# Move the sigmoid finish of the attention gates from VectorE to ScalarE, once per head chunk

A Trainium2 kernel in raw Bass, reviewed for correctness before it was run.

## The reference

~~~python
import jax, jax.numpy as jnp
from jax import lax
import numpy as np
D_MODEL = 1024
BATCH = 1
SEQ = 256
DEPTH = 2
MOBA_HEADS = 8
HEAD_DIM = D_MODEL // MOBA_HEADS
ROT_DIM = HEAD_DIM // 4
ROPE_THETA = 500000.0
MOBA_BLOCK = 256
MOBA_TOPK = 3
MOBA_Q_CHUNK = 32
DSA_HEADS = 8
DSA_KV_HEADS = 2
DSA_TOPK_MAX = 256
DSA_Q_CHUNK = 128
IDX_HEADS = 8
IDX_DIM = 64
IDX_ROT_DIM = IDX_DIM // 4
D_FF = -(-8 * D_MODEL // (3 * 256)) * 256
MOBA_W = MOBA_HEADS * HEAD_DIM
DSA_QW = DSA_HEADS * HEAD_DIM
DSA_KVW = DSA_KV_HEADS * HEAD_DIM
IDX_QW = IDX_HEADS * IDX_DIM
IN_SIZES = (MOBA_W, MOBA_W, MOBA_W, DSA_QW, DSA_KVW, DSA_KVW, IDX_QW, IDX_DIM, IDX_HEADS, D_MODEL, D_MODEL)
N_IN = 3 * MOBA_W + DSA_QW + 2 * DSA_KVW + IDX_QW + IDX_DIM + IDX_HEADS + 2 * D_MODEL
N_MOD = 6
NORM_EPS = 1e-6
NEG_INF = -1e30
kernel_name = "hybrid_moba_dsa_gated_block"
def _rmsnorm(x, g):
    xf = x.astype(jnp.float32)
    y = xf * lax.rsqrt(jnp.mean(xf * xf, axis=-1, keepdims=True) + NORM_EPS)
    return (y * g.astype(jnp.float32)).astype(x.dtype)
def _partial_rope(x, pos, rot_dim):
    half = rot_dim // 2
    inv_freq = ROPE_THETA ** (-jnp.arange(half, dtype=jnp.float32) * 2.0 / rot_dim)
    ang = pos.astype(jnp.float32)[..., None] * inv_freq
    cos = jnp.cos(ang)[:, :, None, :]
    sin = jnp.sin(ang)[:, :, None, :]
    xf = x.astype(jnp.float32)
    x1 = xf[..., :half]
    x2 = xf[..., half:rot_dim]
    out = jnp.concatenate([x1 * cos - x2 * sin, x2 * cos + x1 * sin, xf[..., rot_dim:]], axis=-1)
    return out.astype(x.dtype)
def _moba_attention(q, k, v):
    bsz, seq, nh, dh = q.shape
    nb = -(-seq // MOBA_BLOCK)
    n_sel = min(MOBA_TOPK, nb)
    pad = nb * MOBA_BLOCK - seq
    kp = jnp.pad(k, ((0, 0), (0, pad), (0, 0), (0, 0)))
    vp = jnp.pad(v, ((0, 0), (0, pad), (0, 0), (0, 0)))
    kbh = kp.reshape(bsz, nb, MOBA_BLOCK, nh, dh).transpose(0, 3, 1, 2, 4)
    vbh = vp.reshape(bsz, nb, MOBA_BLOCK, nh, dh).transpose(0, 3, 1, 2, 4)
    kmean = jnp.mean(kbh.astype(jnp.float32), axis=3)
    n_chunks = seq // MOBA_Q_CHUNK
    qc = q.reshape(bsz, n_chunks, MOBA_Q_CHUNK, nh, dh).swapaxes(0, 1)
    bi = jnp.arange(bsz)[:, None, None, None]
    hi = jnp.arange(nh)[None, None, :, None]
    blk_ids = jnp.arange(nb)
    scale = dh ** -0.5
    def one_chunk(args):
        ci, qb = args
        start = ci * MOBA_Q_CHUNK
        q_pos = start + jnp.arange(MOBA_Q_CHUNK)
        own = start // MOBA_BLOCK
        gate = jnp.einsum('bqhd,bhnd->bqhn', qb.astype(jnp.float32), kmean)
        gate = jnp.where(blk_ids < own, gate, NEG_INF)
        _, sel = lax.top_k(gate, n_sel)
        sel_ok = sel < own
        k_sel = kbh[bi, hi, sel]
        v_sel = vbh[bi, hi, sel]
        k_own = lax.dynamic_slice_in_dim(kp, own * MOBA_BLOCK, MOBA_BLOCK, axis=1)
        v_own = lax.dynamic_slice_in_dim(vp, own * MOBA_BLOCK, MOBA_BLOCK, axis=1)
        own_pos = own * MOBA_BLOCK + jnp.arange(MOBA_BLOCK)
        causal = own_pos[None, :] <= q_pos[:, None]
        s_sel = jnp.einsum('bqhd,bqhjkd->bqhjk', qb, k_sel).astype(jnp.float32) * scale
        s_sel = jnp.where(sel_ok[..., None], s_sel, NEG_INF)
        s_sel = s_sel.reshape(bsz, MOBA_Q_CHUNK, nh, n_sel * MOBA_BLOCK)
        s_own = jnp.einsum('bqhd,bkhd->bqhk', qb, k_own).astype(jnp.float32) * scale
        s_own = jnp.where(causal[None, :, None, :], s_own, NEG_INF)
        p = jax.nn.softmax(jnp.concatenate([s_sel, s_own], axis=-1), axis=-1).astype(v.dtype)
        p_sel = p[..., :n_sel * MOBA_BLOCK].reshape(bsz, MOBA_Q_CHUNK, nh, n_sel, MOBA_BLOCK)
        p_own = p[..., n_sel * MOBA_BLOCK:]
        return (jnp.einsum('bqhjk,bqhjkd->bqhd', p_sel, v_sel)
                + jnp.einsum('bqhk,bkhd->bqhd', p_own, v_own))
    out = lax.map(one_chunk, (jnp.arange(n_chunks), qc))
    return out.swapaxes(0, 1).reshape(bsz, seq, nh * dh)
def _dsa_attention(q, k, v, qi, ki, wi):
    bsz, seq, nq, dh = q.shape
    nkv = k.shape[2]
    grp = nq // nkv
    n_top = min(DSA_TOPK_MAX, seq // 4)
    n_chunks = seq // DSA_Q_CHUNK
    qc = q.reshape(bsz, n_chunks, DSA_Q_CHUNK, nq, dh).swapaxes(0, 1)
    qic = qi.reshape(bsz, n_chunks, DSA_Q_CHUNK, IDX_HEADS, IDX_DIM).swapaxes(0, 1)
    wic = wi.reshape(bsz, n_chunks, DSA_Q_CHUNK, IDX_HEADS).swapaxes(0, 1)
    kif = ki.astype(jnp.float32)
    key_pos = jnp.arange(seq)
    bi = jnp.arange(bsz)[:, None, None]
    scale = dh ** -0.5
    idx_scale = IDX_DIM ** -0.5
    def one_chunk(args):
        ci, qb, qib, wib = args
        q_pos = ci * DSA_Q_CHUNK + jnp.arange(DSA_Q_CHUNK)
        logits = jnp.einsum('bqhd,bsd->bqhs', qib.astype(jnp.float32), kif) * idx_scale
        score = jnp.einsum('bqh,bqhs->bqs', wib.astype(jnp.float32), jax.nn.relu(logits))
        score = jnp.where(key_pos[None, None, :] <= q_pos[None, :, None], score, NEG_INF)
        _, idx = lax.top_k(score, n_top)
        valid = idx <= q_pos[None, :, None]
        k_sel = k[bi, idx]
        v_sel = v[bi, idx]
        qg = qb.reshape(bsz, DSA_Q_CHUNK, nkv, grp, dh)
        s = jnp.einsum('bqgrd,bqkgd->bqgrk', qg, k_sel).astype(jnp.float32) * scale
        s = jnp.where(valid[:, :, None, None, :], s, NEG_INF)
        p = jax.nn.softmax(s, axis=-1).astype(v.dtype)
        o = jnp.einsum('bqgrk,bqkgd->bqgrd', p, v_sel)
        return o.reshape(bsz, DSA_Q_CHUNK, nq, dh)
    out = lax.map(one_chunk, (jnp.arange(n_chunks), qc, qic, wic))
    return out.swapaxes(0, 1).reshape(bsz, seq, nq * dh)
def _layer(x, c, positions, w_ada, b_ada, g_pre_mix, g_post_mix, w_in, w_out,
           g_pre_ffn, g_post_ffn, w_gate, w_up, w_down):
    bsz, seq, _ = x.shape
    mod = jax.nn.silu(c) @ w_ada + b_ada
    sh1, sc1, gt1, sh2, sc2, gt2 = [m[:, None, :] for m in jnp.split(mod, N_MOD, axis=-1)]
    h = _rmsnorm(x, g_pre_mix) * (1.0 + sc1) + sh1
    proj = h @ w_in
    cuts = [int(v) for v in np.cumsum(IN_SIZES)[:-1]]
    (qa, ka, va, qb, kb, vb, qi, ki, wi, ga, gb) = jnp.split(proj, cuts, axis=-1)
    qa = _partial_rope(qa.reshape(bsz, seq, MOBA_HEADS, HEAD_DIM), positions, ROT_DIM)
    ka = _partial_rope(ka.reshape(bsz, seq, MOBA_HEADS, HEAD_DIM), positions, ROT_DIM)
    va = va.reshape(bsz, seq, MOBA_HEADS, HEAD_DIM)
    qb = _partial_rope(qb.reshape(bsz, seq, DSA_HEADS, HEAD_DIM), positions, ROT_DIM)
    kb = _partial_rope(kb.reshape(bsz, seq, DSA_KV_HEADS, HEAD_DIM), positions, ROT_DIM)
    vb = vb.reshape(bsz, seq, DSA_KV_HEADS, HEAD_DIM)
    qi = _partial_rope(qi.reshape(bsz, seq, IDX_HEADS, IDX_DIM), positions, IDX_ROT_DIM)
    ki = _partial_rope(ki[:, :, None, :], positions, IDX_ROT_DIM)[:, :, 0, :]
    wi = wi * (IDX_HEADS ** -0.5)
    y_a = _moba_attention(qa, ka, va)
    y_b = _dsa_attention(qb, kb, vb, qi, ki, wi)
    mixed = jax.nn.sigmoid(ga) * y_a + jax.nn.sigmoid(gb) * y_b
    x = x + gt1 * _rmsnorm(mixed @ w_out, g_post_mix)
    h = _rmsnorm(x, g_pre_ffn) * (1.0 + sc2) + sh2
    f = (jax.nn.silu(h @ w_gate) * (h @ w_up)) @ w_down
    return x + gt2 * _rmsnorm(f, g_post_ffn)
def setup_inputs(seed: int = 0) -> dict:
    key = jax.random.key(seed)
    ks = jax.random.split(key, 16)
    f32 = jnp.float32
    x = jax.random.normal(ks[0], (BATCH, SEQ, D_MODEL), f32)
    c = jax.random.normal(ks[1], (BATCH, D_MODEL), f32)
    offset = jax.random.randint(ks[2], (BATCH, 1), 0, 4096, dtype=jnp.int32)
    positions = (offset + jnp.arange(SEQ, dtype=jnp.int32)[None, :]).astype(jnp.int32)
    def nrm(k, shape, fan_in):
        return jax.random.normal(k, shape, f32) * (fan_in ** -0.5)
    def gain(k):
        return 1.0 + 0.05 * jax.random.normal(k, (DEPTH, D_MODEL), f32)
    return {
        "x": x,
        "c": c,
        "positions": positions,
        "w_ada": nrm(ks[3], (DEPTH, D_MODEL, N_MOD * D_MODEL), D_MODEL),
        "b_ada": 0.01 * jax.random.normal(ks[4], (DEPTH, N_MOD * D_MODEL), f32),
        "g_pre_mix": gain(ks[5]),
        "g_post_mix": gain(ks[6]),
        "w_in": nrm(ks[7], (DEPTH, D_MODEL, N_IN), D_MODEL),
        "w_out": nrm(ks[8], (DEPTH, D_MODEL, D_MODEL), D_MODEL),
        "g_pre_ffn": gain(ks[9]),
        "g_post_ffn": gain(ks[10]),
        "w_gate": nrm(ks[11], (DEPTH, D_MODEL, D_FF), D_MODEL),
        "w_up": nrm(ks[12], (DEPTH, D_MODEL, D_FF), D_MODEL),
        "w_down": nrm(ks[13], (DEPTH, D_FF, D_MODEL), D_FF),
    }
def reference(x, c, positions, w_ada, b_ada, g_pre_mix, g_post_mix, w_in, w_out,
              g_pre_ffn, g_post_ffn, w_gate, w_up, w_down):
    for l in range(DEPTH):
        x = _layer(x, c, positions, w_ada[l], b_ada[l], g_pre_mix[l], g_post_mix[l],
                   w_in[l], w_out[l], g_pre_ffn[l], g_post_ffn[l],
                   w_gate[l], w_up[l], w_down[l])
    return x
_drawn_inputs = setup_inputs
def setup_inputs(seed=0):
    import zlib
    import numpy as np
    out = dict(_drawn_inputs(seed))
    spreads = {}
    factors = {}
    for name, (base, spread) in spreads.items():
        noise = np.random.default_rng([zlib.crc32(name.encode()), seed]).standard_normal(out[name].shape)
        drawn = base * np.exp(spread * noise) if base else spread * noise
        out[name] = __import__('jax').numpy.asarray(drawn.astype(out[name].dtype))
    for name, factor in factors.items():
        out[name] = (out[name] * factor).astype(out[name].dtype)
    return out
~~~

## The kernel before

This version passed the check below.

Parts that the change does not touch are left out, as marked.

~~~python
from contextlib import ExitStack
import numpy as np
import concourse.bass as bass
from concourse import mybir
P = 128
D = 1024
SEQ = 256
DEPTH = 2
TT = SEQ // P
KT = D // P
DH = 128
HALF = DH // 4 // 2
IH, IDH = 8, 64
IHALF = IDH // 4 // 2
FF = 2816
N_TOP = SEQ // 4
THETA = 500000.0
EPS = 1e-6
NEG = -1e30
TAKEN = -3e38
SCALE = DH ** -0.5
KV_HEADS = 2
UNIT = 2048
SMALL = IDH + IH
HALF_QI = IH * IDH // 2
FIRST_COLS = (SMALL + HALF_QI, HALF_QI)
N_CHUNK = 15
FIRST_HEAD = 3
HEAD_CHUNKS = ([(False, h) for h in range(4)] + [(True, 0), (False, 4), (True, 2), (False, 5)]
               + [(True, 4), (False, 6), (True, 6), (False, 7)])
N_FF = FF // 256
OUT_UNIT = 1 + 2 * (N_CHUNK - 1)
FFN_UNIT = OUT_UNIT + KT // 2
UNITS = FFN_UNIT + 3 * N_FF
RAW, RING = 3, 5
SPARE = (6, 7)
PIECE = 1024
PARTS = 6
ADA_RING = 2
PAIRS = KT // 2
FIRST_ORDER = (("scale", 0), ("unit", 0), ("shift", 0), ("shift", 1), ("unit", 1),
# ... lines 42 to 44 left out
N_FIRST = P + 3 * KT + HALF + TT
N_CONST = N_FIRST + 3 * P
# ... lines 47 to 49 left out
ALU = mybir.AluOpType
ACT = mybir.ActivationFunctionType
# ... lines 52 to 69 left out
RSQRT_BITS = float(0x5F3759DF - 2 ** 22 - 2 ** 31)
NEWTON = 3
ROUND = 1.5 * 2.0 ** 23
PI_IN = 3.1415925
SPLITS = {2: [u + RING for u in (0, 1, 2)], 3: [u + RING for u in (3, 4)]} \
    | {s: [u + RING for u in chunk_units(0, s - 1)] for s in range(4, N_CHUNK + 1)} \
    | {N_CHUNK + 1: [OUT_UNIT + RING]}
MADE = [p for l in range(DEPTH) for p in (
    (l, GT1), (l, SC2), (l, SH2), (l, GT2), (l + 1, SC1), (l + 1, SH1))][:PARTS * DEPTH - 2]
MIX_PIECES = {1: (2, 0)} | {s: (1, 1) for s in (2, 3, 4)} | {s: (1, 0) for s in (5, 6, 7)} \
    | {s: (1, 1) for s in range(8, 14)} | {14: (1, 0)}
FIRST_PIECES = MIX_PIECES | {1: (0, 0), 9: (2, 1), 13: (2, 1)}
MIX_TABLES = ((8, 12), (5, 11))
def mix_pieces(l, s):
    return (MIX_PIECES | {1: (1, 0), 2: (2, 1)} if l else FIRST_PIECES).get(s, (0, 0))
TOP_STEPS = range(5, 5 + N_TOP // 16)
# ... lines 86 to 92 left out
FIRST_FILL = (4, 5, 18)
FFN_FILL = 2
NORMS = [(-1, False, "x", t) for t in range(TT)] + [n for l in range(DEPTH) for n in (
# ... lines 96 to 100 left out
ATTENDED = [(dsa, h + b) for dsa, h in HEAD_CHUNKS for b in range(1 + dsa)]
HEADS = len(ATTENDED)
def hybrid_decoder_trunk(nc, x_in, c_in, const_in, c_row, scale_first, shift_first, w_ada, b_ada, gains, w_stream, out):
    with ExitStack() as ctx:
        def sb(name, shape, dt=F32):
            return ctx.enter_context(nc.sbuf_tensor(name, shape, dt))
        def sem(name):
            return ctx.enter_context(nc.semaphore(name))
        ps = ctx.enter_context(nc.psum_tensor("ps", [P, 8, 512], F32))
        QKT, SCO, PTB, OUT = 4, 5, 6, 7
# ... lines 111 to 178 left out
        s_mask = sem("causal_mask_landed")
        s_woken = sem("pool_library_called")
        s_hi_part = sem("hi_of_first_half_unit_split")
        s_lo_part = sem("lo_of_first_half_unit_split")
        s_x = sem("x_landed")
        s_raw = [sem(f"raw_landed{i}") for i in range(RAW)]
        s_spare = [sem(f"raw_landed_in_scale_block{i}") for i in range(len(SPARE))]
        s_ada = [sem(f"ada_landed{i}") for i in range(ADA_RING)]
        s_bias = [sem(f"bias_landed{i}") for i in range(3)]
        s_scale_in = [sem(f"first_scale_block_landed{i}") for i in range(2)]
        s_shift_in = [sem(f"first_shift_block_landed{i}") for i in range(4)]
        s_gain = sem("gain_landed")
        s_out = sem("out_stored")
        s_zero = sem("sum_zeroed")
        s_shift = sem("shift_table")
        s_reduced = sem("modulation_reduced")
        s_ang = sem("angles")
        s_rope_t = sem("rotary_tables")
        s_pool = sem("pool_chain")
        s_rstd = sem("rstd_ready")
        s_base = sem("first_half_squares_and_eps")
        s_root = sem("root_taken")
        s_called = sem("root_table_called")
        s_sum = sem("squares_and_eps_added")
        s_minus = sem("minus_identity_made")
        s_taken = sem("high_parts_taken_off")
        s_cs = sem("silu_c")
        s_sin = sem("sines")
        s_hi = sem("hi_split")
        s_pj = sem("pj_copied")
        s_iqk = sem("index_qk_copied")
        s_qkT = sem("qkT_copied")
        s_relu = sem("logits_rectified")
        s_exp = sem("exp_done")
        s_pT = sem("probT_copied")
        s_act_hi = sem("act_hi_split")
        s_block_hi = sem("first_block_of_h_hi_split")
        s_second_hi = sem("second_tile_first_block_high_part_made")
        s_block_h = sem("first_block_of_h_ready")
        s_block_turn = sem("first_block_of_h_turned")
        s_sq = sem("squares_summed")
        s_silu = sem("silu_done")
        s_lo = sem("lo_split")
        s_roped = sem("roped")
        s_iacc = sem("index_summed")
        s_ttr = sem("masked_min")
        s_gated = sem("head_gated")
        s_act_lo = sem("act_lo_split")
        s_h = sem("h_ready")
        s_xup = sem("x_updated")
        s_final = sem("half_result_ready")
        s_m = sem("m_ready")
        s_adause = sem("ada_used")
        s_table = sem("table_made")
        s_dve = sem("dve_chain")
        s_ones = sem("ones_set")
        s_mm = sem("projected")
        s_used = sem("unit_used")
        s_iT = sem("index_turned")
        s_qT = sem("qk_turned")
        s_logit = sem("index_logits")
# ... lines 240 to 259 left out
        N_MM, N_ROPE, N_QT, N_TURN, N_SPLIT = 2 * N_CHUNK, N_CHUNK, N_CHUNK - 2, 12 + 2 * N_FF, 12 + 2 * N_FF
# ... lines 261 to 270 left out
        def raw_freed(U):
            return max(u for u in range(U) if u not in SPARE and raw_no(u) == raw_no(U) - RAW) + 1
        cs_wide = qkT[:, 0:KT * 32].rearrange("p (k n) -> p k n", k=KT)
        scale_rows = (score[:, 0:2 * P], keep[:, 0:2 * P])
        def piece_at(n):
            return ada[:, n % ADA_RING, :], s_ada[n % ADA_RING], 16 * (n // ADA_RING + 1)
        def mm_no(c, t):
            return 2 * t + c + 1 if c < 2 else 2 * c + t + 1
        def turn_no(kind, i):
# ... lines 280 to 290 left out
        def block_bank(kind):
            return SCO if kind == "h1" else 0
        def is_head(c):
            return FIRST_HEAD <= c < N_CHUNK
        def is_pair(c):
            return is_head(c) and HEAD_CHUNKS[c - FIRST_HEAD][0]
        def vhead(c, b=0):
# ... lines 298 to 304 left out
        N_USED = len(used_units[0])
# ... lines 306 to 311 left out
        def wait_multiplied(eng, U):
# ... lines 313 to 315 left out
            elif u < OUT_UNIT:
                c = [chunk_units(l, c)[-1] for c in range(N_CHUNK)].index(u)
                eng.wait_ge(s_mm, l * N_MM + mm_no(c, 1))
            elif u == FFN_UNIT - 1:
                eng.wait_ge(s_y, y_no(l, True, 1))
# ... lines 321 to 327 left out
        def _(sp):
            pieces = [0]
            def load_unit(l, u):
                U = l * UNITS + u
# ... lines 332 to 398 left out
        def _(pool):
            links = [0]
            def link(ins):
                ins.then_inc(s_pool, 1)
                links[0] += 1
# ... lines 404 to 410 left out
            def reduce(n, i):
                pool.wait_ge(s_adause, KT * (n + 1))
                for half in range(2):
                    cols = slice(512 * half, 512 * half + 512)
                    nc.gpsimd.partition_all_reduce(acc[:, cols], tables[i][:, cols], P,
                                                   bass.bass_isa.ReduceOp.add).then_inc(s_reduced, 1)
                    pool.wait_ge(s_reduced, 2 * n + half + 1)
            def finish(n, i, l, which):
# ... lines 419 to 489 left out
        def _(act):
            def split_hi(l, u, part=None):
                U = l * UNITS + u
# ... lines 493 to 500 left out
                if part:
                    a = n // 2
                    nc.scalar.activation(w_hi[:, U % RING, 0:a], src[:, 0:a], ACT.Copy).then_inc(part, 1)
                nc.scalar.activation(w_hi[:, U % RING, a:n], src[:, a:n], ACT.Copy).then_inc(s_hi, 1)
            def copy_chunk(l, c, t):
                act.wait_ge(s_mm, l * N_MM + mm_no(c, t))
                src = ps[:, chunk_bank(l, c, t), :]
                if c < 2 and l:
                    act.wait_ge(s_turn, l * N_TURN + turn_no("h1", 3))
                if c == 0:
                    nc.scalar.activation(kiw[:, t, :], src[:, 0:SMALL], ACT.Copy)
                    nc.scalar.activation(pj[:, 1, t, 0:HALF_QI], src[:, SMALL:FIRST_COLS[0]], ACT.Copy).then_inc(s_pj, 1)
                    return
                dst = pj[:, c % 3, t, :]
                if c == 1:
                    nc.scalar.activation(dst[:, HALF_QI:2 * HALF_QI], src[:, 0:HALF_QI], ACT.Copy).then_inc(s_pj, 1)
                    return
                if c == 4:
                    act.wait_ge(s_iT, l * 3 + 3)
                elif c == 5:
                    act.wait_ge(s_qT, l * N_QT + 1)
                elif c > 5:
                    act.wait_ge(s_gated, l * HEADS + last_head(c - 3) + 1)
                if c == 2:
                    nc.scalar.activation(dst[:, 0:256], src[:, 0:256], ACT.Copy)
                    nc.scalar.activation(vb[:, t, :], src[:, 256:512], ACT.Copy).then_inc(s_pj, 1)
                elif not is_pair(c):
                    nc.scalar.activation(dst[:, 0:384], src[:, 0:384], ACT.Copy)
                    nc.scalar.activation(dst[:, 384:512], src[:, 384:512], ACT.Tanh, scale=0.5).then_inc(s_pj, 1)
                else:
                    d = dst.rearrange("p (h a n) -> p h a n", h=2, a=2)
                    q = src.rearrange("p (h a n) -> p h a n", h=2, a=2)
                    nc.scalar.activation(d[:, :, 0, :], q[:, :, 0, :], ACT.Copy)
                    nc.scalar.activation(d[:, :, 1, :], q[:, :, 1, :], ACT.Tanh, scale=0.5).then_inc(s_pj, 1)
            def softmax_exp(l, v):
                n = l * HEADS + v
                act.wait_ge(s_ttr, n + 1)
                if n:
                    act.wait_ge(s_prT, n)
                if n > 1:
                    act.wait_ge(s_gated, n - 1)
                nc.scalar.activation(prob[:, 0:P], sx[:, 0:P], ACT.Exp, bias=nmax[:, v % 2, 0:1], scale=-1.0,
                                     accum_out=rsum[:, v % 2, 0:1])
                nc.scalar.activation(prob[:, P:3 * P], sx[:, P:3 * P], ACT.Exp, bias=nmax[:, v % 2, 1:2], scale=-1.0,
                                     accum_out=rsum[:, v % 2, 1:2]).then_inc(s_exp, 1)
            def copy_probT(l, v):
                act.wait_ge(s_prT, l * HEADS + v + 1)
                if v:
                    act.wait_ge(s_av, l * HEADS + v)
                else:
                    act.wait_ge(s_iacc, 4 * l + 4)
                nc.scalar.activation(probT, ps[:, PTB, 0:3 * P], ACT.Copy).then_inc(s_pT, 1)
            def copy_qkT(l, c):
                act.wait_ge(s_qT, l * N_QT + c - 1)
                if c == 2:
                    nc.scalar.activation(kbT[:, :], ps[:, QKT, :], ACT.Copy).then_inc(s_qkT, 1)
                    return
                if c > FIRST_HEAD:
                    act.wait_ge(s_sco, l * HEADS + last_head(c - 1) + 1)
                nc.scalar.activation(qkT[:, :], ps[:, QKT, :], ACT.Copy).then_inc(s_qkT, 1)
            def copy_index(l):
                act.wait_ge(s_iT, l * 3 + 1)
                nc.scalar.activation(kiT[:, :], ps[:, OUT, 0:SEQ], ACT.Copy).then_inc(s_iqk, 1)
                for i, bank in enumerate((QKT, PTB)):
                    act.wait_ge(s_iT, l * 3 + 2 + i)
                    nc.scalar.activation(region[:, 512 * i:512 * i + 512], ps[:, bank, :], ACT.Copy).then_inc(s_iqk, 1)
            def rectify(l, i):
                act.wait_ge(s_logit, 4 * l + i + 1)
                if i:
                    act.wait_ge(s_iacc, 4 * l + i)
                for b, bank in enumerate((SCO, OUT)):
                    ins = nc.scalar.activation(relu[:, b, :], ps[:, bank, 0:3 * P], ACT.Relu, scale=float(IDH) ** -0.5)
                ins.then_inc(s_relu, 1)
            def act_hi(l, kind, i, dst, src):
                act.wait_ge(s_turn, l * N_TURN + turn_no(kind, i))
                nc.scalar.activation(dst, src, ACT.Copy).then_inc(s_act_hi, 1)
            def h_hi(l, kind, t, halves=(0, 1)):
                for i in halves:
                    a = 1 if i == 0 and block_alone(kind, t) else 0
                    if kind == "h2" and t and i == 0:
                        a = 1
                        act.wait_ge(s_turn, l * N_TURN + turn_no(kind, 2))
                        nc.scalar.activation(t_hi[:, 0, P:2 * P], ps[:, PTB, 0:P], ACT.Copy).then_inc(s_second_hi, 1)
                    act_hi(l, kind, 2 * t + i, t_hi[:, 4 * i + a:4 * i + 4, t * P:(t + 1) * P],
                           ps[:, PTB + i, a * P:4 * P].rearrange("p (k n) -> p k n", k=4 - a))
            def block_hi(l, kind, t):
                act.wait_ge(s_block_turn, block_no(l, kind))
                nc.scalar.activation(t_hi[:, 0, t * P:(t + 1) * P], ps[:, block_bank(kind), 0:P], ACT.Copy).then_inc(s_block_hi, 1)
            def h_rest(l, kind):
                for i in range(2):
                    act.wait_ge(s_taken, 4 * l + (2 if kind == "h2" else 0) + i - 1)
                    a = 0
                    if kind == "h1" and i == 0:
                        a = 1
                        nc.scalar.activation(t_lo[:, 0, 0:P], ps[:, SCO, 0:P], ACT.Copy)
                    nc.scalar.activation(t_lo[:, 4 * i + a:4 * i + 4, 0:P],
                                         ps[:, PTB + i, a * P:4 * P].rearrange("p (k n) -> p k n", k=4 - a),
                                         ACT.Copy).then_inc(s_act_lo, 1)
            def mix_hi(l, i):
                act_hi(l, "mix", i, mix_at(m_hi, t_hi, i), ps[:, QKT, :].rearrange("p (k n) -> p k n", k=4))
# ... lines 601 to 605 left out
            def sum_squares(n):
# ... lines 607 to 613 left out
                if l < 0:
                    nc.scalar.activation(ps[:, 0:2, :].rearrange("p b n -> p (b n)"), x[:, t, :], ACT.Square,
                                         scale=(2.0 * D) ** -0.5, accum_out=ssq[:, t, 0:1]).then_inc(s_sq, 1)
                    return
                for half in range(2):
# ... lines 619 to 623 left out
                    nc.scalar.activation(junk[:, cols], ps[:, 2 * t + half, :] if of == "y" else x[:, t, cols], ACT.Square,
                                         scale=2.0 * float(D) ** -0.5, accum_out=ssq[:, t, half:half + 1]).then_inc(s_sq, 1)
                turned = not mid and l + 1 < DEPTH and (of, t) == ("y", 1)
                if turned:
                    block_hi(l + 1, "h1", 0)
                act.wait_ge(s_sq, squares(n))
                act.wait_ge(s_base, n - TT + 1)
                nc.scalar.activation(root[:, t:t + 1], ssq[:, t, 1:2], ACT.Sqrt, bias=base[:, t:t + 1]).then_inc(s_root, 1)
                if turned:
                    h_hi(l + 1, "h1", 0, (0,))
                nc.scalar.activation(rms[:, t, 0:1], ssq[:, t, 1:2], ACT.Identity, bias=base[:, t:t + 1]).then_inc(s_sum, 1)
                if mid and of == "y" and t == 1:
                    act.wait_ge(s_act_hi, l * N_SPLIT + turn_no("h2", 0))
# ... lines 637 to 643 left out
            def border(l, mid):
                to, kind = (l, "h2") if mid else (l + 1, "h1")
                own = [n for n, norm in enumerate(NORMS) if norm[:2] == (l, mid)]
                for n in own:
                    if l >= 0 and NORMS[n][2:] == ("x", 1):
                        if not mid:
                            h_hi(to, kind, 0, (1,))
                        h_rest(to, kind)
# ... lines 652 to 654 left out
            def first_hi(k):
# ... lines 656 to 658 left out
                nc.scalar.activation(ffn_m[:, k % 2, :], ps[:, QKT + k % 4, 0:SEQ], ACT.Identity,
                                     bias=first_shift[:, 1, k:k + 1], scale=first_scale[:, k:k + 1]).then_inc(s_first_h, 1)
                act.wait_ge(s_first_h, k + 1)
                nc.scalar.activation(t_hi[:, k, :], ffn_m[:, k % 2, :], ACT.Copy).then_inc(s_first_hi, 1)
            def copy_rows(p):
                act.wait_ge(s_rows, p + 1)
                nc.scalar.activation(scale_rows[p % 2], ps[:, QKT + 2 * p % 4, 2 * P:4 * P], ACT.Copy).then_inc(s_rows_sb, 1)
            act.wait_ge(s_c, 16)
            nc.scalar.activation(cs[:, :], cT[:, :], ACT.Silu).then_inc(s_cs, 1)
            act.wait_ge(s_cs, 1)
            nc.scalar.activation(cs_wide, cs[:, :].rearrange("p (k o) -> p k o", o=1).broadcast_to([P, KT, 32]),
                                 ACT.Copy).then_inc(s_cs_wide, 1)
            sum_squares(0)
            wait_rstd(act, 0)
            nc.scalar.activation(hbuf[:, 0, :], x[:, 0, :], ACT.Copy, scale=rstd[:, 0:1]).then_inc(s_xn, 1)
            copy_rows(0)
            act.wait_ge(s_c_wide, 1)
# ... lines 676 to 678 left out
            split_hi(0, 1)
            first_hi(1)
            copy_rows(1)
            first_hi(2)
            first_hi(3)
            copy_rows(2)
            first_hi(4)
            split_hi(0, 2)
            first_hi(5)
            copy_rows(3)
            act.wait_ge(s_ang, 1)
            nc.scalar.activation(ang[:, 4:6], ang[:, 2:4], ACT.Sin).then_inc(s_sin, 1)
            first_hi(6)
            first_hi(7)
            split_hi(0, 3, s_hi_part)
            act.wait_ge(s_const, 16)
            nc.scalar.activation(minus[:, :], ident, ACT.Copy, scale=-1.0).then_inc(s_minus, 1)
            for l in range(DEPTH):
                copy_chunk(l, 0, 0)
                if l:
                    for u in range(RAW, RING):
                        split_hi(l, u)
                copy_chunk(l, 1, 0)
                if l == 0:
                    copy_chunk(l, 0, 1)
                    split_hi(l, RING - 1, s_hi_part)
                for s in range(2, N_CHUNK):
                    if s == 2 and l:
                        copy_chunk(l, 0, 1)
                    copy_chunk(l, s - 1, 1)
                    if is_pair(s - 3):
                        copy_probT(l, vhead(s - 3, 1))
                    if s == 3:
                        rectify(l, 0)
                    for u in SPLITS[s][:-1]:
                        split_hi(l, u)
                    if is_head(s - 2):
                        softmax_exp(l, vhead(s - 2))
                    if s == 4:
                        rectify(l, 2)
                    if l == 0 and s == 2:
                        copy_chunk(l, 2, 0)
                    if s == 2:
                        copy_index(l)
                    else:
                        copy_qkT(l, s - 1)
                    if is_head(s - 2):
                        copy_probT(l, vhead(s - 2))
                    split_hi(l, SPLITS[s][-1])
                    if s == N_CHUNK - 1:
                        mix_hi(l, 0)
                    if is_pair(s - 2):
                        softmax_exp(l, vhead(s - 2, 1))
                    if s in (3, 4):
                        rectify(l, 2 * (s - 3) + 1)
                    if l or s > 2:
                        copy_chunk(l, s, 0)
                c = N_CHUNK - 1
                copy_chunk(l, c, 1)
                split_hi(l, SPLITS[N_CHUNK][0])
                softmax_exp(l, vhead(c - 1))
                split_hi(l, SPLITS[N_CHUNK][1])
                copy_qkT(l, c)
                copy_probT(l, vhead(c - 1))
                mix_hi(l, 1)
                softmax_exp(l, vhead(c - 1, 1))
                copy_probT(l, vhead(c - 1, 1))
                mix_hi(l, 2)
                softmax_exp(l, vhead(c))
                copy_probT(l, vhead(c))
                split_hi(l, SPLITS[N_CHUNK + 1][0])
                mix_hi(l, 3)
                call_root(2 * l)
                border(l, True)
                for j in range(N_FF):
                    ahead, behind = up_splits(j)
                    for u in ahead[:1]:
                        split_hi(l, u)
                    if j == 1:
                        m_hi_split(l, 0, 1)
                    for t in range(TT):
                        if t:
                            for u in ahead[1:]:
                                split_hi(l, u)
                            if j == N_FF - 1:
                                split_hi(l, behind[0])
                        act.wait_ge(s_up, 2 * (l * N_FF + j) + t + 1)
                        n = l * N_FF + j
                        if n:
                            act.wait_ge(s_m, 2 * n + t - 1)
                        nc.scalar.activation(ffn_s[:, t, :], ps[:, QKT + t, 0:256], ACT.Silu).then_inc(s_silu, 1)
                    if j in (0, N_FF - 1):
# ... lines 771 to 783 left out
        def _(dve):
            links = [0]
            def link(ins):
                ins.then_inc(s_dve, 1)
                links[0] += 1
                dve.wait_ge(s_dve, links[0])
            def split_lo(l, u, part=None, made=None):
                U = l * UNITS + u
# ... lines 792 to 804 left out
            def split_lo_half(l, u, half):
                U = l * UNITS + u
# ... lines 807 to 813 left out
            def add_pieces(many):
                for _ in range(many):
# ... lines 816 to 824 left out
                    nc.vector.scalar_tensor_tensor(out=buf[:, :], in0=src, scalar=cs[:, k:k + 1],
                                                   in1=buf[:, :], op0=ALU.mult, op1=ALU.add).then_inc(s_adause, 1)
                    pieces[0] += 1
            def first_rms():
# ... lines 829 to 856 left out
            def first_columns(k):
                dve.wait_ge(s_mod, k + 1)
                nc.vector.tensor_scalar(first_scale[:, k:k + 1], ps[:, QKT + k % 4, SEQ:SEQ + 1], cols[:, 1, k:k + 1],
                                        cols[:, 0, k:k + 1], ALU.add, ALU.mult)
                dve.wait_ge(s_first_sh, k + 1)
                nc.vector.tensor_tensor(first_shift[:, 1, k:k + 1], first_shift[:, 0, k:k + 1], cols[:, 2, k:k + 1],
                                        ALU.add).then_inc(s_first_cols, 1)
            def first_lo(k):
                dve.wait_ge(s_first_hi, k + 1)
                nc.vector.tensor_tensor(t_lo[:, k, :], ffn_m[:, k % 2, :], t_hi[:, k, :].bitcast(F32),
                                        ALU.subtract).then_inc(s_first_lo, 1)
            def make_table(n):
                table, extra = ((gate_t, 0.0), (scale_t, 1.0))[(n - 1) % 2]
                dve.wait_ge(s_gain, 16 * n)
                nc.vector.scalar_tensor_tensor(out=table[:, :], in0=acc[:, :], scalar=extra, in1=table[:, :],
                                               op0=ALU.add, op1=ALU.mult).then_inc(s_table, 1)
            def rotate(src, dst, heads, width, cos, sin, done):
                half = width // 2
                a = rope_a[:, 0:TT * heads * width].rearrange("p (t h w) -> p t h w", t=TT, h=heads)
                b = rope_b[:, 0:TT * heads * width].rearrange("p (t h w) -> p t h w", t=TT, h=heads)
                for t in range(TT):
# ... lines 878 to 880 left out
                    ins = nc.vector.tensor_tensor(b[:, t], src[:, t], sn, ALU.mult)
                link(ins)
                for t in range(TT):
                    x1, x2 = dst[t]
                    h = x1.shape[1]
                    a1 = a[:, t] if h == heads else a[:, t].broadcast_to([P, h, width])
                    b1 = b[:, t] if h == heads else b[:, t].broadcast_to([P, h, width])
                    nc.vector.tensor_tensor(x1, a1[:, :, 0:half], b1[:, :, half:], ALU.add)
                    ins = nc.vector.tensor_tensor(x2, a1[:, :, half:], b1[:, :, 0:half], ALU.add)
                ins.then_inc(s_roped, 1)
                dve.wait_ge(s_roped, done)
            def rope(l, c):
                done = l * N_ROPE + c + 1
                if c == 0 and l == 0:
                    dve.wait_ge(s_rope_t, 1)
                dve.wait_ge(s_pj, l * N_MM + (3 if c == 0 else 2 * c + 2))
                if c == 0:
                    nc.vector.tensor_scalar(wis[:, :, :], kiw[:, :, IDH:], float(IH) ** -0.5, None, ALU.mult)
                    nc.vector.tensor_copy(kid[:, :, 0, :], kiw[:, :, 0:IDH])
                    link(nc.vector.tensor_copy(kid[:, :, 1, :], kiw[:, :, 0:IDH]))
                    src = kiw[:, :, 0:2 * IHALF].rearrange("p t (h w) -> p t h w", h=1)
                    dst = [(kid[:, t, :, 0:IHALF], kid[:, t, :, IHALF:2 * IHALF]) for t in range(TT)]
                    rotate(src, dst, 1, 2 * IHALF, icos_t, isin_t, done)
                    return
                b = pj[:, c % 3, :, :]
                if c == 1:
                    v = b.rearrange("p t (h w) -> p t h w", h=IH)
                    rotate(v[:, :, :, 0:2 * IHALF],
                           [(v[:, t, :, 0:IHALF], v[:, t, :, IHALF:2 * IHALF]) for t in range(TT)],
                           IH, 2 * IHALF, icos_t, isin_t, done)
                    return
                v = b.rearrange("p t (h w) -> p t h w", h=2 if is_pair(c) else 4)[:, :, 0:2, :]
                rotate(v[:, :, :, 0:2 * HALF],
                       [(v[:, t, :, 0:HALF], v[:, t, :, HALF:2 * HALF]) for t in range(TT)],
                       2, 2 * HALF, cos_t, sin_t, done)
            def mask_scores(l, v):
                n = l * HEADS + v
                dve.wait_ge(s_sco, n + 1)
                if n:
                    dve.wait_ge(s_exp, n)
                m = keep if ATTENDED[v][0] else causal
                for t, cols in enumerate((slice(0, P), slice(P, 3 * P))):
                    ins = nc.vector.tensor_tensor_reduce(sx[:, cols], ps[:, SCO, cols], m[:, cols], -SCALE, 3e38,
                                                         ALU.add, ALU.min, nmax[:, v % 2, t:t + 1])
                ins.then_inc(s_ttr, 1)
            def gate_head(l, c, b):
                v = vhead(c, b)
                dsa, h = ATTENDED[v]
                merge = any(other == h for _, other in ATTENDED[:v])
                gates = pj[:, c % 3, :, (128 + 256 * b if dsa else 384):][:, :, 0:P]
                dve.wait_ge(s_exp, l * HEADS + v + 1)
                nc.vector.reciprocal(rinv[:, :], rsum[:, v % 2, :])
                link(nc.vector.tensor_scalar(gates, gates, 0.5, 0.5, ALU.mult, ALU.add))
                dve.wait_ge(s_av, l * HEADS + v + 1)
                cols = slice(h * DH, (h + 1) * DH)
                for t in range(TT):
                    dst = gtmp[:, t, :] if merge else mixed[:, t, cols]
                    ins = nc.vector.scalar_tensor_tensor(out=dst, in0=ps[:, OUT, t * P:(t + 1) * P],
                                                         scalar=rinv[:, t:t + 1], in1=gates[:, t, :],
                                                         op0=ALU.mult, op1=ALU.mult)
                if merge:
                    link(ins)
                    ins = nc.vector.tensor_tensor(mixed[:, :, cols], mixed[:, :, cols], gtmp, ALU.add)
                ins.then_inc(s_gated, 1)
                dve.wait_ge(s_gated, l * HEADS + v + 1)
            def add_index(l, i):
                dve.wait_ge(s_relu, 4 * l + i + 1)
                if l == 0 and i == 0:
                    dve.wait_ge(s_mask, 16)
                for b in range(2):
                    for t, cols in enumerate((slice(0, P), slice(P, 3 * P))):
                        first = i == 0 and b == 0
                        ins = nc.vector.scalar_tensor_tensor(
                            out=score[:, cols], in0=relu[:, b, cols], scalar=wis[:, t, 2 * i + b:2 * i + b + 1],
                            in1=causal[:, cols] if first else score[:, cols], op0=ALU.mult, op1=ALU.add)
                    if b == 0:
                        link(ins)
                ins.then_inc(s_iacc, 1)
                dve.wait_ge(s_iacc, 4 * l + i + 1)
            def take_top(last):
                for t, cols in enumerate((slice(0, P), slice(P, 3 * P))):
                    ins = nc.vector.max(max8[:, t, :], score[:, cols])
                link(ins)
                for t, cols in enumerate((slice(0, P), slice(P, 3 * P))):
                    ins = nc.vector.match_replace(score[:, cols], max8[:, t, :], score[:, cols], TAKEN)
                link(ins)
                if last:
                    link(nc.vector.tensor_scalar(keep[:, :], score[:, :], 0.5 * TAKEN, NEG, ALU.is_gt, ALU.mult))
                    link(nc.vector.tensor_tensor(keep[:, :], keep[:, :], causal, ALU.add))
            def act_lo(l, kind, i, dst, src, hi):
                dve.wait_ge(s_act_hi, l * N_SPLIT + turn_no(kind, i))
# ... lines 972 to 983 left out
            def normed(l, mid, t):
# ... lines 985 to 989 left out
                inverse_root(n, (lambda: scale_part(t, 832, 928), lambda: scale_part(t, 928, D)))
                if t == 0 and not mid:
                    first_half(NORMS.index((l, mid, "y", 1)))
                wait_rstd(dve, n)
                dve.wait_ge(s_dve, made[t])
                alone = P if block_alone("h2" if mid else "h1", t) else 0
                if alone:
                    nc.vector.scalar_tensor_tensor(out=hbuf[:, t, 0:P], in0=hbuf[:, t, 0:P],
                                                   scalar=rstd[:, t:t + 1], in1=shift_t[:, 0:P],
                                                   op0=ALU.mult, op1=ALU.add).then_inc(s_block_h, 1)
                for cols in (slice(alone, 512), slice(512, D)):
                    nc.vector.scalar_tensor_tensor(out=hbuf[:, t, cols], in0=hbuf[:, t, cols],
                                                   scalar=rstd[:, t:t + 1], in1=shift_t[:, cols],
                                                   op0=ALU.mult, op1=ALU.add).then_inc(s_h, 1)
            def first_half(n):
                t = NORMS[n][3]
                dve.wait_ge(s_sq, squares(n, 0))
                nc.vector.tensor_scalar(base[:, t:t + 1], ssq[:, t, 0:1], 4.0 * EPS, None, ALU.add).then_inc(s_base, 1)
            def inverse_root(n, parts):
                t = NORMS[n][3]
# ... lines 1010 to 1051 left out
            def added(l, mid, t):
                wait_rstd(dve, NORMS.index((l, mid, "y", t)))
                dve.wait_ge(s_dve, made[t])
                if not mid and l + 1 == DEPTH:
                    for i in range(2):
                        cols = slice(512 * i, 512 * i + 512)
                        nc.vector.scalar_tensor_tensor(out=x[:, t, cols], in0=hbuf[:, t, cols], scalar=rstd[:, t:t + 1],
                                                       in1=x[:, t, cols], op0=ALU.mult, op1=ALU.add).then_inc(s_final, 1)
                    return
                for i in range(2):
                    cols = slice(512 * i, 512 * i + 512)
                    nc.vector.scalar_tensor_tensor(out=x[:, t, cols], in0=hbuf[:, t, cols], scalar=rstd[:, t:t + 1],
                                                   in1=x[:, t, cols], op0=ALU.mult, op1=ALU.add).then_inc(s_xup, 1)
            made = [0, 0]
            def border(l, mid):
# ... lines 1067 to 1211 left out
        def _(pe):
# ... lines 1213 to 1261 left out
            def project(l, c, t, between=None):
# ... lines 1263 to 1267 left out
                elif c == 2:
                    pe.wait_ge(s_pj, l * N_MM + 1 + 2 * t)
                else:
                    pe.wait_ge(s_pj, l * N_MM + mm_no(c - 2, t))
                if c == 0:
                    hi_then_lo(l, "h1", t, ps[:, bank, 0:cols], cols, lambda k: units[k // 4]).then_inc(s_mm, 1)
                    return
                per = KT // len(units)
                for k in range(KT):
                    U = l * UNITS + units[k // per]
# ... lines 1278 to 1289 left out
            def down(l, u, t, hi, lo, first, last, between=None, lo_split=0):
                U = l * UNITS + u
# ... lines 1292 to 1349 left out
            def index_logits(l, i):
# ... lines 1351 to 1353 left out
                elif l == 0:
                    pe.wait_ge(s_pj, mm_no(2, 0))
                for b, bank in enumerate((SCO, OUT)):
                    rows = slice(IDH * b, IDH * (b + 1))
# ... lines 1358 to 1513 left out
            def third_chunk(t, half):
                u = chunk_units(0, 2)[half]
                if t and half == 0:
                    pe.wait_ge(s_pj, mm_no(0, 1))
                for pair in range(2):
                    both = (2 * pair, 2 * pair + 1)
# ... lines 1520 to 1548 left out
            def out_unit(l, i, t, between=None):
# ... lines 1550 to 1555 left out
                if i == 0:
                    pe.wait_ge(s_pj, l * N_MM + mm_no(N_CHUNK - 1, t))
                down(l, OUT_UNIT + i, t, mix_at(m_hi, t_hi, i), mix_at(m_lo, t_lo, i), i == 0, i == KT // 2 - 1, between)
            def up(l, j, t, between=None):
# ... lines 1560 to 1564 left out
                for k in range(KT):
                    U = l * UNITS + up_unit(j) + k // 4
# ... lines 1567 to 1664 left out
_INS = ("x_in", "c_in", "const_in", "c_row", "scale_first", "shift_first", "w_ada", "b_ada", "gains", "w_stream")
# ... lines 1666 to 1719 left out
def kernel(**inputs):
# ... lines 1721 to 1724 left out
    args = [nc.dram_tensor(n, arrays[n].shape, mybir.dt.from_np(arrays[n].dtype), kind="ExternalInput").ap() for n in _INS]
    out = nc.dram_tensor("out", (TT, P, D), F32, kind="ExternalOutput").ap()
# ... lines 1727 to 1730 left out
~~~

## The change

The output gates are sigmoids built as 0.5·tanh(x/2) + 0.5. ScalarE already takes the tanh while copying a projected chunk out of PSUM, and VectorE applied the final scale and offset in `gate_head`, once per head. The change gives that step to ScalarE: a new `finish_gates` rewrites all gate columns of a chunk in place with one Copy activation (scale 0.5, bias 0.5) and counts it on a new semaphore, `s_gates`. `gate_head` then only waits for that count, which takes one instruction per head off the busy VectorE.

~~~diff
--- before.py
+++ after.py
@@ -205,8 +205,9 @@
         s_cs = sem("silu_c")
         s_sin = sem("sines")
         s_hi = sem("hi_split")
         s_pj = sem("pj_copied")
+        s_gates = sem("gates_finished")
         s_iqk = sem("index_qk_copied")
         s_qkT = sem("qkT_copied")
         s_relu = sem("logits_rectified")
         s_exp = sem("exp_done")
@@ -531,8 +532,16 @@
                     d = dst.rearrange("p (h a n) -> p h a n", h=2, a=2)
                     q = src.rearrange("p (h a n) -> p h a n", h=2, a=2)
                     nc.scalar.activation(d[:, :, 0, :], q[:, :, 0, :], ACT.Copy)
                     nc.scalar.activation(d[:, :, 1, :], q[:, :, 1, :], ACT.Tanh, scale=0.5).then_inc(s_pj, 1)
+            def finish_gates(l, c):
+                if not is_head(c):
+                    return
+                act.wait_ge(s_pj, l * N_MM + mm_no(c, 1))
+                gates = pj[:, c % 3, :, 384:512]
+                if is_pair(c):
+                    gates = pj[:, c % 3, :, :].rearrange("p t (h a n) -> p t h a n", h=2, a=2)[:, :, :, 1, :]
+                nc.scalar.activation(gates, gates, ACT.Copy, bias=0.5, scale=0.5).then_inc(s_gates, 1)
             def softmax_exp(l, v):
                 n = l * HEADS + v
                 act.wait_ge(s_ttr, n + 1)
                 if n:
@@ -705,8 +714,9 @@
                 for s in range(2, N_CHUNK):
                     if s == 2 and l:
                         copy_chunk(l, 0, 1)
                     copy_chunk(l, s - 1, 1)
+                    finish_gates(l, s - 2)
                     if is_pair(s - 3):
                         copy_probT(l, vhead(s - 3, 1))
                     if s == 3:
                         rectify(l, 0)
@@ -734,10 +744,12 @@
                     if l or s > 2:
                         copy_chunk(l, s, 0)
                 c = N_CHUNK - 1
                 copy_chunk(l, c, 1)
+                finish_gates(l, c - 1)
                 split_hi(l, SPLITS[N_CHUNK][0])
                 softmax_exp(l, vhead(c - 1))
+                finish_gates(l, c)
                 split_hi(l, SPLITS[N_CHUNK][1])
                 copy_qkT(l, c)
                 copy_probT(l, vhead(c - 1))
                 mix_hi(l, 1)
@@ -929,9 +941,9 @@
                 merge = any(other == h for _, other in ATTENDED[:v])
                 gates = pj[:, c % 3, :, (128 + 256 * b if dsa else 384):][:, :, 0:P]
                 dve.wait_ge(s_exp, l * HEADS + v + 1)
                 nc.vector.reciprocal(rinv[:, :], rsum[:, v % 2, :])
-                link(nc.vector.tensor_scalar(gates, gates, 0.5, 0.5, ALU.mult, ALU.add))
+                dve.wait_ge(s_gates, l * (N_CHUNK - FIRST_HEAD) + c - FIRST_HEAD + 1)
                 dve.wait_ge(s_av, l * HEADS + v + 1)
                 cols = slice(h * DH, (h + 1) * DH)
                 for t in range(TT):
                     dst = gtmp[:, t, :] if merge else mixed[:, t, cols]
~~~

## The check

The check is the build for the chip, then a run in the instruction-level simulator with its race detector on. The run must end, and the outputs must be finite and agree with the reference within bounds. The ways it can end:

A. it passes
B. a data race: two accesses to the same memory (SBUF, PSUM or DRAM) that nothing orders, a PSUM bank conflict among them
C. a semaphore race: a wait that different increments can meet, or an increment or clear that is not ordered with a wait and can change what the wait sees
D. deadlock or hang: instructions wait on each other for ever, whether the build finds the cycle, the simulator stops, or the run times out
E. NaN or inf turns up in an output or on the way
F. wrong values: finite, but they differ from the reference by more than the check allows
G. a read of memory that was never written or still holds another tile's data, or an access out of bounds
H. the build refuses the kernel: no space, an operand or instruction that the hardware rules do not allow, or a check of the builder such as low-precision accumulation
I. the chip stops the program with an error

## The review, before the run

**Count of `s_gates`.** In the step loop `finish_gates(l, s - 2)` runs for s = 2..14, so c = 0..12, and `is_head` lets c = 3..12 through. The tail adds c = 13 and c = 14. That gives 12 increments per layer in chunk order. The wait is `l * (N_CHUNK - FIRST_HEAD) + c - FIRST_HEAD + 1`: 1 for chunk 3, 12 for chunk 14, 13 for chunk 3 of layer 1. It matches, and only ScalarE increments it.

**Deadlock.** `finish_gates` waits only for `s_pj >= l * N_MM + mm_no(c, 1)`. That is 8 for chunk 3 at s = 5, when `copy_chunk(l, 4, 1)` has already issued increment 10. Chunk 14 needs 30, also already issued. Each call precedes the same chunk's `softmax_exp`, and `gate_head` waits for `s_exp` first. There is no cycle.

**ScalarE read after write.** The tanh writes come from the same engine. The `s_pj` wait covers both t halves, because the chunk's t = 1 copy is the later one.

**Columns.** Single chunks use 384:512. Pair chunks use block a = 1 of each 256-wide half, so 128:256 and 384:512. These equal the slices `gate_head` reads, `128 + 256 * b` or `384`. Both heads of a pair are finished by one call, so no gate is scaled twice.

**Neighbours in `pj`.** `rope` writes only the first 32 columns of the q/k blocks, disjoint from the gates. Reuse of slot c % 3 still waits on `s_gated`, which follows VectorE's reads of the gates.

**Numerics and operands.** 0.5·tanh(x/2) + 0.5 is unchanged. Copy takes an immediate scale elsewhere in the kernel; the immediate bias is new here but is the plain affine of the activation.

**`rinv`, the least trusted place.** The old lines were:

`nc.vector.reciprocal(rinv[:, :], rsum[:, v % 2, :])`
`link(nc.vector.tensor_scalar(gates, gates, 0.5, 0.5, ALU.mult, ALU.add))`

`link` increments `s_dve` when the `tensor_scalar` completes and makes VectorE wait for that value. Completion is in order, so this wait also proved that the reciprocal before it had finished. The removed line therefore ordered two things: the gates and `rinv`.

The new code replaces only the first. After the reciprocal come `dve.wait_ge(s_gates, ...)` and `dve.wait_ge(s_av, ...)`. Then `scalar_tensor_tensor` reads `scalar=rinv[:, t:t + 1]`.

- `s_gates` comes from ScalarE, whose finish depends on `s_pj` and not on this reciprocal.
- `s_av` comes from TensorE. Its chain for head v is `s_exp`, probability transpose, `copy_probT`, matmul. The reciprocal carries no increment, and the first VectorE signal after it is `s_gated` for the same head, which is sent after the read. So nothing TensorE waited for can prove the reciprocal complete.

For v = 0 both semaphores can already be at their targets when the reciprocal issues, so the reader follows it directly. This recurs for every head of both layers.

Program order on VectorE does not close this. The Trainium skill's page "VectorE: DVE Perf Modes" says the pipeline drain does not make a same-engine read after write safe, and that a `[P,1]` statistic used as the next instruction's per-partition scalar is read stale. This is that form, with a reciprocal as the writer. The kernel treats the rule as binding elsewhere: `take_top` links each stage, `add_index` links between b = 0 and b = 1, `rotate` waits on its own `s_roped`, and the merge path links `gtmp`.

The reuse of `rinv` by the next head is safe, since `gate_head` ends with its own `s_gated` wait. Only the write-to-read edge is missing. The race detector should report the reciprocal against the multiply before any values are compared.

Chances: A 6%, B 86%, C 1%, D 2%, E 0.5%, F 2%, G 0.5%, H 1.5%, I 0.5%.

Forecast: B

## The result

The version failed with a data race.

~~~text
RaceCondition: Single-core race (core 0)
READ(rinv) without proper synchronization with prior op WRITE(rinv) which is DVE instruction #173, but this READ is only synchronized with DVE instructions through #172.
Prior Instruction I-2528 : DVE Reciprocal wait:S[exp_done]>=1 out=[dt.float32@rinv_set:[[2, 128], [1, 2]]] in=[dt.float32@rsum_set:[[4, 128], [1, 2]]] 
Current Instruction I-2531 : DVE TensorScalarPtr wait:S[head_out]>=1 out=[dt.float32@mixed_set:[[2048, 128], [1, 128]]] in=[dt.float32@ps_set+3584:[[4096, 128], [1, 128]], dt.float32@rinv_set:[[2, 128], [1, 1]], dt.float32@pj_set+384:[[3072, 128], [1, 128]]] op0=AluOpType.mult reverse0=False op1=AluOpType.mult reverse1=False apply_transpose=False is_tensor_scalar_addr=False is_scalar_tensor_tensor=True is_tensor_tensor_scan=False negate_second_output=False 
~~~

## The repair

A later version passed the same check. Against the failing version:

~~~diff
--- before.py
+++ after.py
@@ -935,19 +935,19 @@
                     ins = nc.vector.tensor_tensor_reduce(sx[:, cols], ps[:, SCO, cols], m[:, cols], -SCALE, 3e38,
                                                          ALU.add, ALU.min, nmax[:, v % 2, t:t + 1])
                 ins.then_inc(s_ttr, 1)
             def gate_head(l, c, b):
                 v = vhead(c, b)
                 dsa, h = ATTENDED[v]
                 merge = any(other == h for _, other in ATTENDED[:v])
                 gates = pj[:, c % 3, :, (128 + 256 * b if dsa else 384):][:, :, 0:P]
                 dve.wait_ge(s_exp, l * HEADS + v + 1)
-                nc.vector.reciprocal(rinv[:, :], rsum[:, v % 2, :])
+                link(nc.vector.reciprocal(rinv[:, :], rsum[:, v % 2, :]))
                 dve.wait_ge(s_gates, l * (N_CHUNK - FIRST_HEAD) + c - FIRST_HEAD + 1)
                 dve.wait_ge(s_av, l * HEADS + v + 1)
                 cols = slice(h * DH, (h + 1) * DH)
                 for t in range(TT):
                     dst = gtmp[:, t, :] if merge else mixed[:, t, cols]
                     ins = nc.vector.scalar_tensor_tensor(out=dst, in0=ps[:, OUT, t * P:(t + 1) * P],
                                                          scalar=rinv[:, t:t + 1], in1=gates[:, t, :],
                                                          op0=ALU.mult, op1=ALU.mult)
                 if merge:
~~~

## Why

**The fault.** In the failing version `gate_head` reads:

`nc.vector.reciprocal(rinv[:, :], rsum[:, v % 2, :])`
`dve.wait_ge(s_gates, l * (N_CHUNK - FIRST_HEAD) + c - FIRST_HEAD + 1)`
`dve.wait_ge(s_av, l * HEADS + v + 1)`

The loop over t then issues `scalar_tensor_tensor` with `scalar=rinv[:, t:t + 1]`. The reciprocal increments no semaphore, and no wait between it and the multiply stands for its completion.

Before the change the next line was `link(nc.vector.tensor_scalar(gates, gates, 0.5, 0.5, ALU.mult, ALU.add))`. `link` makes VectorE wait for its own count on `s_dve`. That `tensor_scalar` came after the reciprocal, so the wait covered the reciprocal as well. The line had two jobs: finishing the gates and ordering `rinv`. The change moved the first to ScalarE and dropped the second.

**Why the other two waits do not help.** `s_gates` is raised by ScalarE, whose `finish_gates` waits on `s_pj` only. `s_av` follows from the exponentials, which precede the reciprocal, through TensorE and ScalarE steps that do not wait for it. The first VectorE increment after the reciprocal is on the last multiply that reads `rinv` (`s_gated`, or `s_dve` through `link(ins)` where heads merge), so it comes after the read.

**The tool's text.** The prior instruction waits `S[exp_done]>=1`, and `l * HEADS + v + 1` is 1 only for l = 0, v = 0. The current one reads `ps_set+3584`, which is 7 × 512: bank OUT, t = 0. It reads `pj_set+384` (slot 0 of chunk 3, t = 0) and writes `mixed_set` at offset 0 (head 0). So this is the first head of layer 0, first token tile.

The reciprocal is VectorE instruction #173, and the read is synchronized only through #172. What VectorE knows complete reaches to just before the reciprocal and misses it by exactly one.

**The repair.** One line changes: `link(nc.vector.reciprocal(rinv[:, :], rsum[:, v % 2, :]))`. The reciprocal now increments `s_dve`, and VectorE waits for that count before the multiply. This restores a real completion edge, so it cures the fault rather than hiding it. Both the t = 0 and t = 1 reads are covered, for every head, because `gate_head` is the shared code. `links[0]` is a running count, so the wait value follows by itself.

Every other line of the repair's diff is context. `finish_gates`, its semaphore and its call places stay as they were, and the later version passed, so they were not the cause.

**Not settled.** The run stopped at the first report. Whether the simulator would have produced wrong values from this read is not shown. The time cost of the restored wait is not shown either.

## On a chip

It could do harm: the Trainium skill's page "VectorE: DVE Perf Modes" reports a `[P,1]` statistic from `tensor_reduce`, used by the next VectorE instruction as its scalar with no semaphore between, read stale on trn2; a reciprocal as the writer is not the case it measured. Here the t = 0 multiply could take an unwritten `rinv` or the previous head's, unless VectorE happens to stall long enough on `s_gates` or `s_av`; the t = 1 read has one VectorE instruction in between, which in the cases that page measured was enough to remove the effect. No chip run is shown.

## The review in hindsight

The review was right in letter, buffer and instruction pair. The deciding step was to ask what the removed line ordered besides its own result: "The removed line therefore ordered two things: the gates and `rinv`." It then checked each remaining wait for a path back to the reciprocal: `s_gates` depends on `s_pj`, `s_av` on the exponentials, and `s_gated` comes after the read.

It also declined to accept program order on one engine, and backed that with the kernel's own habit of linking each VectorE stage in `take_top` and `add_index`. The run names the same write and the same read for v = 0.

Two shades were missing. The review names `s_gated` as the first VectorE signal after the reciprocal, but where heads merge `link(ins)` raises `s_dve` first, also after the reads. The review also treats both reads of `rinv` alike, while the page it cites says one intervening VectorE instruction removed the stale read in its measured cases, so on a chip the t = 0 read is the more exposed one. Neither touches the forecast, since the detector asks for an ordering edge in either case.

## What to carry to other kernels

When a change deletes or moves an instruction that carried a semaphore increment, list every earlier instruction on that engine whose completion the matching wait also proved, and find a new edge for each. A wait on another engine's semaphore helps only if that engine's increment depends on the completion of the write in question. On VectorE, program order does not make a `[P,1]` result safe as the next instruction's scalar operand; put the increment on the producer and wait for it.
